# Moving the low-half weight splits of blocks 2 and 3 from the vector engine to GpSimd during the later layer norms

A Trainium2 kernel in raw Bass, reviewed for correctness before it was run.

## The reference

~~~python
import math
import jax
import jax.numpy as jnp
from jax import lax
import numpy as np
D_MODEL = 2048
BATCH = 1
SEQ = 256
DEPTH = 2
N_META = 16
HEAD_DIM = 64
SSM_WIDTH = D_MODEL // 2
SSM_GROUP = 16
SSM_GROUPS = SSM_WIDTH // SSM_GROUP
SSM_STATE = 64
FOX_WIDTH = D_MODEL // 4
FOX_HEADS = FOX_WIDTH // HEAD_DIM
DSA_WIDTH = D_MODEL - SSM_WIDTH - FOX_WIDTH
DSA_HEADS = DSA_WIDTH // HEAD_DIM
KV_RANK = D_MODEL // 16
IDX_HEADS = 16
IDX_DIM = 64
TOPK_MAX = 256
ROPE_THETA = 500000.0
ROT_DIM = HEAD_DIM // 4
D_FF = 11 * D_MODEL // 4
CONV_WIDTH = 3
Q_BLOCK = 128
LN_EPS = 1e-5
RMS_EPS = 1e-6
NEG_INF = -1e30
DT_MIN = 0.001
DT_MAX = 0.1
ALPHA = (2.0 * DEPTH) ** 0.25
BETA = (8.0 * DEPTH) ** -0.25
IN_SPLITS = (SSM_WIDTH, FOX_WIDTH, FOX_WIDTH, FOX_WIDTH, FOX_HEADS, DSA_WIDTH, KV_RANK,
             IDX_HEADS * IDX_DIM, IDX_DIM, IDX_HEADS)
IN_WIDTH = sum(IN_SPLITS)
SPLIT_POINTS = tuple(int(s) for s in np.cumsum(IN_SPLITS)[:-1])
GROUP_SPLIT_POINTS = (SSM_WIDTH, SSM_WIDTH + FOX_WIDTH)
kernel_name = 'hybrid_s5_fox_dsa_trunk'
def _layer_norm(x, g, b):
    xf = x.astype(jnp.float32)
    mu = jnp.mean(xf, axis=-1, keepdims=True)
    var = jnp.mean(jnp.square(xf - mu), axis=-1, keepdims=True)
    y = (xf - mu) * lax.rsqrt(var + LN_EPS) * g.astype(jnp.float32) + b.astype(jnp.float32)
    return y.astype(x.dtype)
def _rms_norm(x, g):
    xf = x.astype(jnp.float32)
    y = xf * lax.rsqrt(jnp.mean(jnp.square(xf), axis=-1, keepdims=True) + RMS_EPS) * g.astype(jnp.float32)
    return y.astype(x.dtype)
def _rope_tables(n):
    pos = jnp.arange(n, dtype=jnp.float32)
    inv_freq = ROPE_THETA ** (-jnp.arange(0, ROT_DIM, 2, dtype=jnp.float32) / ROT_DIM)
    ang = pos[:, None] * inv_freq[None, :]
    return jnp.cos(ang), jnp.sin(ang)
def _partial_rope(x, cos, sin):
    half = ROT_DIM // 2
    xr = x[..., :ROT_DIM].astype(jnp.float32)
    x1, x2 = xr[..., :half], xr[..., half:]
    c = cos[None, :, None, :]
    s = sin[None, :, None, :]
    rot = jnp.concatenate([x1 * c - x2 * s, x2 * c + x1 * s], axis=-1).astype(x.dtype)
    return jnp.concatenate([rot, x[..., ROT_DIM:]], axis=-1)
def _to_query_blocks(a, pad):
    a = jnp.pad(a, [(0, 0), (pad, 0)] + [(0, 0)] * (a.ndim - 2))
    a = a.reshape(a.shape[0], a.shape[1] // Q_BLOCK, Q_BLOCK, *a.shape[2:])
    return jnp.moveaxis(a, 1, 0)
def _from_query_blocks(o, pad):
    o = jnp.moveaxis(o, 0, 1)
    o = o.reshape(o.shape[0], o.shape[1] * o.shape[2], *o.shape[3:])
    return o[:, pad:]
def _query_positions(n, pad):
    kpos = jnp.arange(n, dtype=jnp.int32)
    qpos = jnp.concatenate([jnp.zeros((pad,), jnp.int32), kpos]).reshape(-1, Q_BLOCK)
    return kpos, qpos
def _complex_affine_combine(e1, e2):
    a1r, a1i, b1r, b1i = e1
    a2r, a2i, b2r, b2i = e2
    return (a1r * a2r - a1i * a2i,
            a1r * a2i + a1i * a2r,
            a2r * b1r - a2i * b1i + b2r,
            a2r * b1i + a2i * b1r + b2i)
def _s5_mixer(u, lam_re, lam_im, log_dt, b_re, b_im, c_re, c_im, d_skip, glu_w, glu_b):
    f32 = jnp.float32
    bsz, n, _ = u.shape
    uf = u.astype(f32)
    ug = uf.reshape(bsz, n, SSM_GROUPS, SSM_GROUP)
    lr, li = lam_re.astype(f32), lam_im.astype(f32)
    dt = jnp.exp(log_dt.astype(f32))[:, None]
    mag = jnp.exp(lr * dt)
    ab_re, ab_im = mag * jnp.cos(li * dt), mag * jnp.sin(li * dt)
    den = lr * lr + li * li
    nr, ni = ab_re - 1.0, ab_im
    zr = (nr * lr + ni * li) / den
    zi = (ni * lr - nr * li) / den
    br, bi = b_re.astype(f32), b_im.astype(f32)
    bb_re = zr[..., None] * br - zi[..., None] * bi
    bb_im = zr[..., None] * bi + zi[..., None] * br
    bu_re = jnp.einsum('gpc,btgc->btgp', bb_re, ug)
    bu_im = jnp.einsum('gpc,btgc->btgp', bb_im, ug)
    a_re = jnp.broadcast_to(ab_re, (1, n) + ab_re.shape)
    a_im = jnp.broadcast_to(ab_im, (1, n) + ab_im.shape)
    _, _, s_re, s_im = lax.associative_scan(_complex_affine_combine, (a_re, a_im, bu_re, bu_im), axis=1)
    y = (jnp.einsum('gcp,btgp->btgc', c_re.astype(f32), s_re)
         - jnp.einsum('gcp,btgp->btgc', c_im.astype(f32), s_im))
    y = y.reshape(bsz, n, SSM_WIDTH) + d_skip.astype(f32) * uf
    g = jax.nn.gelu(y)
    out = g * jax.nn.sigmoid(g @ glu_w.astype(f32) + glu_b.astype(f32))
    return out.astype(u.dtype)
def _fox_attention(q, k, v, f_logit, f_bias):
    f32 = jnp.float32
    bsz, n, h, dh = q.shape
    log_f = jax.nn.log_sigmoid(f_logit.astype(f32) + f_bias.astype(f32))
    cum = jnp.cumsum(log_f, axis=1)
    cum_k = jnp.transpose(cum, (0, 2, 1))
    pad = (-n) % Q_BLOCK
    kpos, qpos = _query_positions(n, pad)
    scale = dh ** -0.5
    def block(args):
        qb, cq, pq = args
        s = jnp.einsum('bqhd,bkhd->bhqk', qb, k, preferred_element_type=f32) * scale
        s = s + jnp.transpose(cq, (0, 2, 1))[..., None] - cum_k[:, :, None, :]
        s = jnp.where((kpos[None, :] <= pq[:, None])[None, None], s, NEG_INF)
        p = jax.nn.softmax(s, axis=-1)
        return jnp.einsum('bhqk,bkhd->bqhd', p.astype(v.dtype), v)
    out = lax.map(block, (_to_query_blocks(q, pad), _to_query_blocks(cum, pad), qpos))
    return _from_query_blocks(out, pad)
def _dsa_attention(q, k, v, iq, ik, iw, topk):
    f32 = jnp.float32
    bsz, n, h, dh = q.shape
    k_flat = k.reshape(bsz, n, h * dh)
    v_flat = v.reshape(bsz, n, h * dh)
    ikf = ik.astype(f32)
    pad = (-n) % Q_BLOCK
    kpos, qpos = _query_positions(n, pad)
    scale = dh ** -0.5
    bidx = jnp.arange(bsz)[:, None]
    def block(args):
        qb, iqb, iwb, pq = args
        logits = jnp.einsum('bqjd,bkd->bqjk', iqb.astype(f32), ikf) * (IDX_DIM ** -0.5)
        score = jnp.einsum('bqjk,bqj->bqk', jax.nn.relu(logits), iwb.astype(f32) * (IDX_HEADS ** -0.5))
        score = jnp.where((kpos[None, :] <= pq[:, None])[None], score, NEG_INF)
        _, idx = lax.top_k(score, topk)
        flat = idx.reshape(bsz, Q_BLOCK * topk)
        kg = k_flat[bidx, flat].reshape(bsz, Q_BLOCK, topk, h, dh)
        vg = v_flat[bidx, flat].reshape(bsz, Q_BLOCK, topk, h, dh)
        s = jnp.einsum('bqhd,bqkhd->bhqk', qb, kg, preferred_element_type=f32) * scale
        valid = (idx <= pq[None, :, None])[:, None]
        s = jnp.where(valid, s, NEG_INF)
        p = jax.nn.softmax(s, axis=-1)
        return jnp.einsum('bhqk,bqkhd->bqhd', p.astype(vg.dtype), vg)
    out = lax.map(block, (_to_query_blocks(q, pad), _to_query_blocks(iq, pad),
                          _to_query_blocks(iw, pad), qpos))
    return _from_query_blocks(out, pad)
def _mixer(h, cos, sin, topk, w_in, lam_re, lam_im, log_dt, b_re, b_im, c_re, c_im, d_skip,
           glu_w, glu_b, f_bias, kv_norm_g, w_kv_up, mix_norm_g, w_out):
    bsz, n, _ = h.shape
    proj = h @ w_in
    u, fq, fk, fv, ff, dq, ckv, iq, ik, iw = jnp.split(proj, SPLIT_POINTS, axis=-1)
    y_ssm = _s5_mixer(u, lam_re, lam_im, log_dt, b_re, b_im, c_re, c_im, d_skip, glu_w, glu_b)
    y_fox = _fox_attention(fq.reshape(bsz, n, FOX_HEADS, HEAD_DIM), fk.reshape(bsz, n, FOX_HEADS, HEAD_DIM),
                           fv.reshape(bsz, n, FOX_HEADS, HEAD_DIM), ff, f_bias)
    kv = _rms_norm(ckv, kv_norm_g) @ w_kv_up
    dk, dv = jnp.split(kv, 2, axis=-1)
    dq = _partial_rope(dq.reshape(bsz, n, DSA_HEADS, HEAD_DIM), cos, sin)
    dk = _partial_rope(dk.reshape(bsz, n, DSA_HEADS, HEAD_DIM), cos, sin)
    dv = dv.reshape(bsz, n, DSA_HEADS, HEAD_DIM)
    iq = _partial_rope(iq.reshape(bsz, n, IDX_HEADS, IDX_DIM), cos, sin)
    ik = _partial_rope(ik[:, :, None, :], cos, sin)[:, :, 0, :]
    y_dsa = _dsa_attention(dq, dk, dv, iq, ik, iw, topk)
    g_ssm, g_fox, g_dsa = jnp.split(mix_norm_g, GROUP_SPLIT_POINTS)
    y = jnp.concatenate([_rms_norm(y_ssm, g_ssm),
                         _rms_norm(y_fox.reshape(bsz, n, FOX_WIDTH), g_fox),
                         _rms_norm(y_dsa.reshape(bsz, n, DSA_WIDTH), g_dsa)], axis=-1)
    return y @ w_out
def _conv_ffn(h, w_up, conv_w, conv_b, w_down):
    a = h @ w_up
    c = a.shape[-1]
    a = lax.conv_general_dilated(a, conv_w[:, None, :].astype(a.dtype), window_strides=(1,),
                                 padding=[(CONV_WIDTH - 1, 0)],
                                 dimension_numbers=('NWC', 'WIO', 'NWC'),
                                 feature_group_count=c) + conv_b
    val, gate = jnp.split(a, 2, axis=-1)
    return (jax.nn.silu(gate) * val) @ w_down
def setup_inputs(seed: int = 0) -> dict:
    key = jax.random.key(seed)
    ks = jax.random.split(key, 32)
    f32 = jnp.float32
    L = DEPTH
    def nrm(k, shape, scale):
        return jax.random.normal(k, shape, f32) * scale
    x = nrm(ks[0], (BATCH, SEQ, D_MODEL), 1.0)
    meta_tokens = nrm(ks[1], (N_META, D_MODEL), 1.0)
    ln_in_g = 1.0 + nrm(ks[2], (D_MODEL,), 0.02)
    ln_in_b = nrm(ks[3], (D_MODEL,), 0.02)
    w_in = nrm(ks[4], (L, D_MODEL, IN_WIDTH), D_MODEL ** -0.5)
    n_idx = jnp.arange(SSM_STATE, dtype=f32)
    ssm_lam_re = -0.5 + nrm(ks[5], (L, SSM_GROUPS, SSM_STATE), 0.01)
    ssm_lam_im = jnp.pi * n_idx + nrm(ks[6], (L, SSM_GROUPS, SSM_STATE), 0.01)
    ssm_log_dt = jax.random.uniform(ks[7], (L, SSM_GROUPS), f32, math.log(DT_MIN), math.log(DT_MAX))
    b_scale = (2.0 * SSM_GROUP) ** -0.5
    ssm_b_re = nrm(ks[8], (L, SSM_GROUPS, SSM_STATE, SSM_GROUP), b_scale)
    ssm_b_im = nrm(ks[9], (L, SSM_GROUPS, SSM_STATE, SSM_GROUP), b_scale)
    c_scale = SSM_STATE ** -0.5
    ssm_c_re = nrm(ks[10], (L, SSM_GROUPS, SSM_GROUP, SSM_STATE), c_scale)
    ssm_c_im = nrm(ks[11], (L, SSM_GROUPS, SSM_GROUP, SSM_STATE), c_scale)
    ssm_d = nrm(ks[12], (L, SSM_WIDTH), 1.0)
    ssm_glu_w = nrm(ks[13], (L, SSM_WIDTH, SSM_WIDTH), SSM_WIDTH ** -0.5)
    ssm_glu_b = nrm(ks[14], (L, SSM_WIDTH), 0.02)
    fox_f_bias = jax.random.uniform(ks[15], (L, FOX_HEADS), f32, 2.0, 5.0)
    kv_norm_g = 1.0 + nrm(ks[16], (L, KV_RANK), 0.02)
    w_kv_up = nrm(ks[17], (L, KV_RANK, 2 * DSA_WIDTH), KV_RANK ** -0.5)
    mix_norm_g = 1.0 + nrm(ks[18], (L, D_MODEL), 0.02)
    w_out = nrm(ks[19], (L, D_MODEL, D_MODEL), BETA * D_MODEL ** -0.5)
    ln1_g = 1.0 + nrm(ks[20], (L, D_MODEL), 0.02)
    ln1_b = nrm(ks[21], (L, D_MODEL), 0.02)
    w_up = nrm(ks[22], (L, D_MODEL, 2 * D_FF), D_MODEL ** -0.5)
    conv_w = nrm(ks[23], (L, CONV_WIDTH, 2 * D_FF), CONV_WIDTH ** -0.5)
    conv_b = nrm(ks[24], (L, 2 * D_FF), 0.02)
    w_down = nrm(ks[25], (L, D_FF, D_MODEL), BETA * D_FF ** -0.5)
    ln2_g = 1.0 + nrm(ks[26], (L, D_MODEL), 0.02)
    ln2_b = nrm(ks[27], (L, D_MODEL), 0.02)
    return {'x': x, 'meta_tokens': meta_tokens, 'ln_in_g': ln_in_g, 'ln_in_b': ln_in_b, 'w_in': w_in,
            'ssm_lam_re': ssm_lam_re, 'ssm_lam_im': ssm_lam_im, 'ssm_log_dt': ssm_log_dt,
            'ssm_b_re': ssm_b_re, 'ssm_b_im': ssm_b_im, 'ssm_c_re': ssm_c_re, 'ssm_c_im': ssm_c_im,
            'ssm_d': ssm_d, 'ssm_glu_w': ssm_glu_w, 'ssm_glu_b': ssm_glu_b, 'fox_f_bias': fox_f_bias,
            'kv_norm_g': kv_norm_g, 'w_kv_up': w_kv_up, 'mix_norm_g': mix_norm_g, 'w_out': w_out,
            'ln1_g': ln1_g, 'ln1_b': ln1_b, 'w_up': w_up, 'conv_w': conv_w, 'conv_b': conv_b,
            'w_down': w_down, 'ln2_g': ln2_g, 'ln2_b': ln2_b}
def reference(x, meta_tokens, ln_in_g, ln_in_b, w_in, ssm_lam_re, ssm_lam_im, ssm_log_dt,
              ssm_b_re, ssm_b_im, ssm_c_re, ssm_c_im, ssm_d, ssm_glu_w, ssm_glu_b, fox_f_bias,
              kv_norm_g, w_kv_up, mix_norm_g, w_out, ln1_g, ln1_b, w_up, conv_w, conv_b,
              w_down, ln2_g, ln2_b):
    bsz, seq, _ = x.shape
    topk = min(TOPK_MAX, seq // 4)
    meta = jnp.broadcast_to(meta_tokens[None].astype(x.dtype), (bsz, N_META, D_MODEL))
    h = _layer_norm(jnp.concatenate([meta, x], axis=1), ln_in_g, ln_in_b)
    cos, sin = _rope_tables(seq + N_META)
    for l in range(DEPTH):
        m = _mixer(h, cos, sin, topk, w_in[l], ssm_lam_re[l], ssm_lam_im[l], ssm_log_dt[l],
                   ssm_b_re[l], ssm_b_im[l], ssm_c_re[l], ssm_c_im[l], ssm_d[l], ssm_glu_w[l],
                   ssm_glu_b[l], fox_f_bias[l], kv_norm_g[l], w_kv_up[l], mix_norm_g[l], w_out[l])
        h = _layer_norm(ALPHA * h + m, ln1_g[l], ln1_b[l])
        f = _conv_ffn(h, w_up[l], conv_w[l], conv_b[l], w_down[l])
        h = _layer_norm(ALPHA * h + f, ln2_g[l], ln2_b[l])
    return h[:, N_META:, :]
_drawn_inputs = setup_inputs
def setup_inputs(seed=0):
    import zlib
    import numpy as np
    out = dict(_drawn_inputs(seed))
    spreads = {}
    factors = {'ssm_lam_re': 8.0,
     'ssm_glu_b': 8.0,
     'kv_norm_g': 4.913,
     'mix_norm_g': 3.784,
     'conv_b': 4.173}
    for name, (base, spread) in spreads.items():
        noise = np.random.default_rng([zlib.crc32(name.encode()), seed]).standard_normal(out[name].shape)
        drawn = base * np.exp(spread * noise) if base else spread * noise
        out[name] = jnp.asarray(drawn.astype(out[name].dtype))
    for name, factor in factors.items():
        out[name] = (out[name] * factor).astype(out[name].dtype)
    return out
~~~

## The kernel before

This version passed the check below.

Parts that the change does not touch are left out, as marked.

~~~python
from contextlib import ExitStack
import concourse.bass as bass
import numpy as np
from concourse import mybir
F32 = mybir.dt.float32
F32R = mybir.dt.float32r
ALU = mybir.AluOpType
ACT = mybir.ActivationFunctionType
AX_X = mybir.AxisListType.X
P = 128
D_MODEL, SEQ, N_META, DEPTH = 2048, 256, 16, 2
NT = SEQ + N_META
HEAD = 64
SSM_W, GROUP, STATE = D_MODEL // 2, 16, 64
HEADS = 8
KV_RANK = 128
IDX_HEADS = 16
TOPK = min(256, SEQ // 4)
D_FF = 11 * D_MODEL // 4
ALPHA = (2.0 * DEPTH) ** 0.25
LN_EPS, RMS_EPS = 1e-5, 1e-6
NEG = -1e30
HALF_PI = 1.5707963
TAKEN = -3e38
SCALE = HEAD ** -0.5
TWO_PI_LOW = 6.283185
ROUND = 12582912.0
DT = D_MODEL // P
FT = D_FF // P
UT = SSM_W // P
ST = SSM_W // GROUP * STATE // P
MASK_T = 96
QT = [(s, min(MASK_T, NT - s)) for s in range(0, NT, MASK_T)]
NQ = len(QT)
KB = 4
SLOTS = 4
PHASES = {"in": (15, DT // KB, 1), "glu": (4, UT // KB, 4), "late": (2, DT // KB, 2), "gated": (8, UT // KB, 4),
          "fox": (8, 1, 1), "out": (8, 1, 8), "up": (FT, DT // KB, 2), "down": (8, FT // KB, 8)}
SPLIT = ("in", "glu", "late", "gated", "fox", "out", "up", "down")
RAMP = (8, 5)
BLOCKS_PER_LAYER = sum(g * b for g, b, _ in PHASES.values())
GROUPS_PER_LAYER = sum(g for p, (g, _, _) in PHASES.items() if p != "in")
SPLIT_PER_LAYER = sum(PHASES[p][0] * PHASES[p][1] for p in SPLIT)
def first_block(layer, phase):
    names = list(PHASES)
    return layer * BLOCKS_PER_LAYER + sum(PHASES[n][0] * PHASES[n][1] for n in names[:names.index(phase)])
def first_group(layer, phase):
    names = list(PHASES)[1:]
    return layer * GROUPS_PER_LAYER + sum(PHASES[n][0] for n in names[:names.index(phase)])
def first_split(layer, phase):
    return layer * SPLIT_PER_LAYER + sum(PHASES[n][0] * PHASES[n][1] for n in SPLIT[:SPLIT.index(phase)])
def first_low(layer, phase):
# ... lines 53 to 56 left out
CH = 4
NJ = NT // CH
PW = CH + 1
TILES_IN = 2 * PHASES["in"][0]
BLOCKS_IN = 2 * TILES_IN
WIDE = 4
WOVEN = 2 * WIDE
FIRST_BLOCKS = [0, 4, 1, 5, 2, 3, 6, 7]
AHEAD = 5
IN_ORDER = [(t, b) for b in range(2) for t in range(WIDE)] + [(t, b) for t in range(WIDE, TILES_IN) for b in range(2)]
STEPS = 2 * UT + 1
# ... lines 68 to 73 left out
ROPE_STEPS = {6: (0,), 7: (1, 2), 8: (3, 4), 9: (5, 6), 10: (7, 8), 13: (9,), 14: (10,), 15: (11, 12)}
ROPES = 17
LATE_ROPES = {9: 13, 10: 14, 17: 15, 18: 16}
MS_STEP = 6
KV_STEPS = {11: (0, 1), 12: (2, 3), 13: (4, 5), 14: (6, 7)}
GATE_STEP, FORMS_STEP, CUM_STEP = 8, 11, 12
SIDE = ([("rope", 0), ("ms", 0)] + [("rope", r) for r in range(1, 9)] + [("kv", t) for t in range(4)] +
        [("rope", 9), ("kv", 4), ("kv", 5), ("rope", 10), ("kv", 6), ("kv", 7), ("rope", 11), ("rope", 12)])
GELU_PARTS = {STEPS - 2: (0, UT // 2), STEPS - 1: (UT // 2, UT - 1)}
def side_bank(kind, n):
    return 2 + SIDE.index((kind, n)) % 2
CHUNKS = DT // 2
PIVOT = 4
EARLY = 6
NORM_PARTS = 1 + (DT - EARLY) // 2
SQ_DOWN = 12
SQ_PLACE = {3: 6, 4: 8, 5: 10, 6: 2, 7: 6}
LAST_T0 = (N_META - 2, N_META)
UNITS = 2 * HEADS * NQ
# ... lines 93 to 99 left out
S_BANKS = (4, 5, 3)
V_BANKS = (4, 5, 7, 4, 5, 7)
Y_BANKS = (2, 2, 2, 4, 5, 6)
GATE_NORM = 3
GATED_FROM = 16
FOX_NORM = UNITS // 2 + 3
DRAIN_PARTS = {UNITS: range(0, 2), UNITS + 1: range(2, 3), UNITS + 2: range(3, 4)}
# ... lines 107 to 111 left out
CONST = {}
# ... lines 113 to 117 left out
CONST_COLS = _at
PARAM = {}
# ... lines 120 to 126 left out
PARAM_COLS = _at
DECAY_COLS = PARAM["ln_in_g"][0]
def hybrid_trunk(nc, x, stream, consts, params, ssm_b, ssm_c, w_kv, out):
    with ExitStack() as ctx:
        def sem(name):
            return ctx.enter_context(nc.semaphore(name))
# ... lines 133 to 161 left out
        assert e <= nc.sbuf_usable_end, (e, nc.sbuf_usable_end)
        end = nc.sbuf_usable_end
        sq_first, e = place("sq_first", [P, DT, NT], at=high)
        first_pivot, _ = place("first_pivot", [P, NT], at=e)
        sq_down, sq_down_end = place("sq_down", [P, SQ_DOWN, NT], at=w_lo_end)
        small, e = place("small", [P, 20, ST], at=w_lo_end)
        flat, e = place("flat", [P, 4, ST, PW], at=e)
        assert e <= sq_down_end <= end, (e, end)
        proj, e = place("proj", [P, 36, NT], at=high)
        kv, e = place("kv", [P, 8, NT], at=e)
        y_lo = [place("gated_lo", [P, UT, NT], F32R, at=e)[0], place("attended_lo", [P, UT, NT], F32R, at=high)[0]]
        in_lo = [place("in_lo_a", [P, SLOTS // 2, KB, 2 * P], F32R, at=e)[0]]
        yssm, e = place("yssm", [P, UT, NT], at=e)
        gated_w = [place(f"gated_w{b}", [P, KB, 2 * P], F32R, at=a)[0] for b, a in enumerate(
            (high + 4 * NT * IQ0, high + 4 * NT * IQ0 + 4 * KB * 2 * P, high + 4 * NT * FV0, e))]
        wkv, e = place("wkv", [P, 1024], at=e)
        cst, e = place("cst", [P, CONST_COLS], at=e)
        ident_r, e = place("ident_r", [P, MASK_T], F32R, at=e)
        causal_r, e = place("causal_r", [P, MASK_T], F32R, at=e)
        sel_r, e = place("sel_r", [P, 2 * HEADS], F32R, at=e)
        mixer_end = e
        sq_out, _ = place("sq_out", [P, DT, NT], at=mixer_end)
        v_tok, e = place("v_tok", [P, 2, NQ, 512], at=mixer_end)
        y_tok, e = place("y_tok", [P, 2, NQ, 512], at=e)
        gate_sq, _ = place("gate_sq", [P, UT, NT], at=e - UT * NT * 4)
        work, e2 = place("work", [P, 2, NQ, NT], at=e)
        probs, e2 = place("probs", [P, 3, NT], at=e2)
        pt, e2 = place("pt", [P, 2, NQ, MASK_T], at=e2)
        relu, e2 = place("relu", [P, 4, NT], at=e2)
        dsa_bias, e = place("dsa_bias", [P, NQ, NT], F32R, at=e2)
        top8, e = place("top8", [P, NQ, 8], at=e)
        iw_tok, e = place("iw_tok", [P, NQ, 32], at=e)
        stat, e = place("stat", [P, 5, 8], at=e)
        attention_end = e
        y_at = (end - DT * NT * 4) // 32 * 32
        assert e <= y_at and w_lo_end <= y_at
        y_hi, _ = place("y_hi", [P, DT, NT], F32R, at=y_at)
        u_lo, e = place("u_lo", [P, UT, NT], F32R, at=attention_end)
        assert e <= y_at
        glu_w = [gated_w[3]] + [place(f"glu_w{b}", [P, KB, 2 * P], F32R, at=a)[0] for b, a in enumerate(
            (high + 4 * NT * FV0, high + 4 * NT * 36 + 4 * NT * 4))]
        b_st, e = place("b_st", [P, UT, 2, 4, GROUP], at=mixer_end)
        c_st, e = place("c_st", [P, UT, 2, 4, GROUP], at=e)
        abp, e = place("abp", [P, CH, 2, 4, 2 * GROUP], at=e)
        cap, e = place("cap", [P, 2, 2, 4, PW, 2 * GROUP], at=e)
        kexp, e = place("kexp", [P, CH, 4, 2 * GROUP], at=e)
        more_lo, e = place("in_lo_b", [P, SLOTS // 2, KB, 2 * P], F32R, at=e)
        in_lo.append(more_lo)
        abt, e = place("abt", [P, CH, 2, P], at=e)
        rot, e = place("rot", [P, 3, 4, 2, NJ], at=e)
        table, e = place("table", [P, 4, 4, NJ], at=e)
        turns, e = place("turns", [P, 2, 4, NJ], at=e)
        decay, e = place("decay", [P, 4, 2 * NJ], at=e)
        states, e = place("states", [P, 4, 2, NJ], at=e)
        terms, e = place("terms", [P, 2, 8, PW, GROUP], at=max(e, y_at))
        fgate, e = place("fgate", [8, 2, NT], at=e)
        side, e = place("side", [P, 2, NT], at=max(e, y_at + UT * NT * 4))
        cum, e = place("cum", [P, NT], F32R, at=e)
        a_re, e = place("a_re", [P, UT, 2, 4, PW], at=max(e, sq_down_end))
        a_im, e = place("a_im", [P, UT, 2, 4, PW], at=e)
        angle, e = place("angle", [P, ST, PW], at=e)
        mag, e = place("mag", [P, ST, PW], at=e)
        z_re, e = place("z_re", [P, ST], at=e)
        z_im, e = place("z_im", [P, ST], at=e)
        assert e <= end, (e, end)
        ps = ctx.enter_context(nc.psum_tensor("ps", [P, 8, 512], F32))
        def const(name, rows=P, cols=None):
# ... lines 229 to 240 left out
        def group_done(n, g):
            return first_group((n - 1) // 2, "out" if n % 2 else "down") + g + 3
        def w_low(phase, slot):
            if phase == "in":
                return in_lo[slot // 2][:, slot % 2, :, :]
            if phase == "glu":
                return glu_w[slot][:, :, :]
            return gated_w[slot][:, :, :] if phase in ("late", "gated", "fox", "out") else w_lo[:, slot, :, :]
        def rope_bank(r):
            return side_bank("rope", r) if r < 13 else 2
        def param(name, at, n=1, rows=P):
            o = PARAM[name][0] + at
            return par[0:rows, o:o + n]
        w_loaded = [sem(f"w_loaded{s}") for s in range(SLOTS)]
        block_used = sem("block_used")
        hi_made, in_lo_made, lo_made = sem("hi_made"), sem("in_lo_made"), sem("lo_made")
        psum_free, in_read = sem("psum_free"), sem("in_read")
        x_loaded = [sem(f"x_loaded{c}") for c in range(4)]
        decay_loaded, folded = sem("decay_loaded"), sem("folded")
        par_loaded, mix_loaded, ones_made = sem("par_loaded"), sem("mix_loaded"), sem("ones_made")
        mean_made, centered, squared, var_made, dev_made = (sem(n) for n in (
            "mean_made", "centered", "squared", "var_made", "dev_made"))
        first_sum, pivot_made, spread_made, mean_summed = sem("first_sum"), sem("pivot_made"), sem("spread_made"), sem("mean_summed")
        h_summed, sq_summed, scaled = sem("h_summed"), sem("sq_summed"), sem("scaled")
        h_made, xhi_made, xlo_made = sem("h_made"), sem("xhi_made"), sem("xlo_made")
        dt_made, freq_made, trig_made, c_made = (sem(n) for n in ("dt_made", "freq_made", "trig_made", "c_made"))
        turns_made, table_made, abs_made, zeroed = (sem(n) for n in ("turns_made", "table_made", "abs_made", "zeroed"))
        abp_made, abt_mm, abt_made, cap_made, k_mm, kexp_made, skip_made = (sem(n) for n in (
            "abp_made", "abt_mm", "abt_made", "cap_made", "k_mm", "kexp_made", "skip_made"))
        p_made, p_read, s_made, y_mm, y_read = (sem(n) for n in ("p_made", "p_read", "s_made", "y_mm", "y_read"))
        gelu_made, uhi_made, ulo_made, sig_made, glu_made, glu_sq, glu_ms, glu_sd, ymul = (sem(n) for n in (
            "gelu_made", "uhi_made", "ulo_made", "sig_made", "glu_made", "glu_sq", "glu_ms", "glu_sd", "ymul"))
        glu_summed = sem("glu_summed")
        rot_made, roped = sem("rot_made"), sem("roped")
        ckv_sq, ckv_ms, ckv_sd, ckv_normed, kv_mm, kv_made = (sem(n) for n in (
            "ckv_sq", "ckv_ms", "ckv_sd", "ckv_normed", "kv_mm", "kv_made"))
        f_neg, f_exp, f_ln, cum_made = sem("f_neg"), sem("f_exp"), sem("f_ln"), sem("cum_made")
        vt_made, fox_v_made, dsa_v_made = sem("vt_made"), sem("fox_v_made"), sem("dsa_v_made")
        iwt_made, iw_made = sem("iwt_made"), sem("iw_made")
        idx_mm, idx_relu, idx_used, bias_made = sem("idx_mm"), sem("idx_relu"), sem("idx_used"), sem("bias_made")
        score_made, max_made, prob_made, ptr_made, pt_made, o_made, den_made, o_read = (sem(n) for n in (
            "score_made", "max_made", "prob_made", "ptr_made", "pt_made", "o_made", "den_made", "o_read"))
        ysq, ysd, ynorm, yt_mm, yt_made = (sem(n) for n in ("ysq", "ysd", "ynorm", "yt_mm", "yt_made"))
        yhi_made, ylo_made = sem("yhi_made"), sem("ylo_made")
        cpar_made, conv_a, conv1_made, gate_made = sem("cpar_made"), sem("conv_a"), sem("conv1_made"), sem("gate_made")
        prod_made, ghi_made, g_made = sem("prod_made"), sem("ghi_made"), sem("g_made")
        dve_step = sem("dve_step")
        stored = sem("stored")
        block = ctx.enter_context(nc.Block())
        @block.sync
        def _(sp):
            for c in range(4):
                sp.dma_start(h[:, 4 * c:4 * c + 4, :], x[:, 4 * c:4 * c + 4, :]).then_inc(x_loaded[c], 16)
                if c == 0:
                    sp.dma_start(par[:, 0:DECAY_COLS], params[:, 0:DECAY_COLS]).then_inc(decay_loaded, 16)
            for b in range(SLOTS):
                sp.dma_start(raw[:, b, :, :], stream[b].rearrange("p (k m) -> p k m", k=KB)).then_inc(w_loaded[b], 16)
            sp.dma_start(par[:, DECAY_COLS:PARAM_COLS], params[:, DECAY_COLS:PARAM_COLS]).then_inc(par_loaded, 16)
            for l in range(DEPTH):
                mixer, gates = (first_block(l, p) + SLOTS for p in ("in", "glu"))
                end_at = min(first_block(l + 1, "in") + SLOTS, DEPTH * BLOCKS_PER_LAYER)
                for first, last, free, count in ((mixer, gates, in_lo_made, first_low(l, "in")),
                                                 (gates, end_at, lo_made, first_low(l, "glu"))):
                    with sp.Fori(0, (last - first) // SLOTS) as it:
                        for b in range(SLOTS):
                            src = stream[bass.ds(it * SLOTS + (first + b), 1), :, :].rearrange("a p (k m) -> p (a k) m", k=KB)
                            sp.wait_ge(free, it * SLOTS + (count + b + 1))
                            sp.dma_start(raw[:, b, :, :], src).then_inc(w_loaded[b], 16)
            for c in range(4):
                sp.wait_ge(h_made, CHUNKS * 2 * DEPTH + 2 * (c + 1))
                sp.dma_start(out[:, 4 * c:4 * c + 4, :], h[:, 4 * c:4 * c + 4, :]).then_inc(stored, 16)
            sp.wait_ge(stored, 64)
        @block.gpsimd
        def _(pool):
            nc.gpsimd.memset(ones[:, :], 1.0).then_inc(ones_made, 1)
            for l in range(DEPTH):
                if l:
                    pool.wait_ge(mean_made, 2 * l + 1)
                else:
                    pool.wait_ge(par_loaded, 16)
                pool.dma_start(cst[:, :], consts).then_inc(mix_loaded, 16)
                pool.dma_start(wkv[:, :], w_kv[l]).then_inc(mix_loaded, 16)
                pool.dma_start(b_st[:, :, :, :, :], ssm_b[l]).then_inc(mix_loaded, 16)
                pool.dma_start(c_st[:, :, :, :, :], ssm_c[l]).then_inc(mix_loaded, 16)
                nc.gpsimd.memset(abp[:, :, :, :, :], 0.0).then_inc(zeroed, 1)
                nc.gpsimd.memset(cap[:, :, :, :, :, :], 0.0).then_inc(zeroed, 1)
                nc.gpsimd.memset(kexp[:, :, :, :], 0.0).then_inc(zeroed, 1)
                if l == DEPTH - 1:
                    nc.gpsimd.memset(proj[:, IQ0:IQ0 + 8, 0:LAST_T0[0]], 0.0).then_inc(zeroed, 1)
                    nc.gpsimd.memset(proj[:, FQ0:FQ0 + 8, 0:LAST_T0[0]], 0.0).then_inc(zeroed, 1)
        @block.tensor
        def _(pe):
            def query_t0(l):
                return LAST_T0[0] if l == DEPTH - 1 else 0
            def products(l, phase, rhs, ready, t0=0, wide=None):
                groups, blocks, body = PHASES[phase]
                b0, g0 = first_block(l, phase), first_group(l, phase)
                s0 = first_low(l, phase)
                with ExitStack() as loop:
                    it = loop.enter_context(pe.Fori(1, groups // body)) if groups > body else 0
                    for g in range(body):
                        pe.wait_ge(psum_free, it * body + g0 + g + 1)
                        for b in range(blocks):
                            n = g * blocks + b
                            slot = (b0 + n) % SLOTS
                            pe.wait_ge(lo_made, it * (body * blocks) + (s0 + n + 1))
                            banks = out_banks(phase, g)
                            if wide:
                                wide_block(phase, slot, b, banks.start, blocks * KB, wide, ready if g == 0 else None, t0)
                            else:
                                split_block(phase, slot, b, banks, blocks * KB, rhs, ready if ready and g == 0 else None, t0)
                        if phase != "up" and g == 2:
                            pe.wait_ge(h_summed, 2 * (2 * l + (phase == "down")) + 2)
                            for k in range(2):
                                mm = pe.matmul(ps[:, 4, 0:NT], ones[:, :], hsum[:, k, :], start=k == 0, stop=k == 1)
                            mm.then_inc(pivot_made, 1)
            def split_block(phase, slot, b, banks, tiles, rhs, ready=None, t0=0, part=range(KB)):
                lo_w = w_low(phase, slot)
                for kk in part:
                    k = b * KB + kk
# ... lines 361 to 363 left out
                    for j in range(2):
                        acc = ps[:, banks.start + banks.step * j, t0:NT]
                        cols = slice(j * P, j * P + P)
                        pe.matmul(acc, lo_w[:, kk, cols], hi, start=k == 0, stop=False)
                        pe.matmul(acc, w_hi[:, slot, kk, cols], lo, start=False, stop=False)
                        mm = pe.matmul(acc, w_hi[:, slot, kk, cols], hi, start=False, stop=k == tiles - 1)
                if KB - 1 in part:
                    mm.then_inc(block_used, 1)
            def wide_block(phase, slot, b, bank, tiles, both, ready, t0):
                lo_w, n = w_low(phase, slot), NT - t0
                for kk in range(KB):
                    k = b * KB + kk
# ... lines 376 to 384 left out
            def first_blocks(l, phase, places, lows, t0=0):
                sets = [(n, FIRST_BLOCKS[n] // KB, (first_block(l, phase) + n) % SLOTS) for n in places]
                b = FIRST_BLOCKS[places[0]] % KB
                for kk in range(KB):
                    k = b * KB + kk
                    if k % 2 == 0:
                        pe.wait_ge(xlo_made, CHUNKS * (2 * l + (phase == "up")) + k // 2 + 1)
                    for n, p, slot in sets:
                        if kk == 0:
# ... lines 394 to 405 left out
            def first_norm_sums():
# ... lines 407 to 410 left out
                pe.wait_ge(x_loaded[0], 16)
                pe.matmul(ps[:, 4, 0:NT], ones[:, :], h[:, 0, :], start=True, stop=True).then_inc(first_sum, 1)
                unread_products(RAMP[1])
                for k in range(DT):
# ... lines 415 to 417 left out
                mm.then_inc(mean_made, 1)
                pe.wait_ge(sq_summed, 1)
                for k in range(2):
                    mm = pe.matmul(ps[:, 6, 0:NT], ones[:, :], sq_first[:, k, :], start=k == 0, stop=k == 1)
                mm.then_inc(var_made, 1)
            def layer_norm_sums(n):
# ... lines 424 to 433 left out
                for i, k in enumerate((last, last + 1, 0, 1)):
                    if i == 0:
                        pe.wait_ge(squared, squared_by(n, NORM_PARTS - 1))
                    elif i == 2:
                        pe.wait_ge(sq_summed, n + 1)
                    mm = pe.matmul(ps[:, 6, 0:NT], ones[:, :], squares_of(n)[:, k, :], start=i == 0, stop=i == 3)
                mm.then_inc(var_made, 1)
# ... lines 441 to 479 left out
            def in_blocks(l, blocks):
                for n in blocks:
# ... lines 482 to 491 left out
                    if b == 0:
                        pe.wait_ge(in_read, l * TILES_IN + (t - 1 if t >= WIDE + 2 else t - WIDE + 1))
                    pe.wait_ge(in_lo_made, first_low(l, "in") + n + 1)
                    lo_w, hi_w = (w.rearrange("p k (j c) -> p (k j) c", j=2) for w in (w_low("in", slot), w_hi[:, slot, :, :]))
                    t0 = query_t0(l) if IQ0 <= t < IQ0 + 8 or FQ0 <= t < FQ0 + 4 else 0
# ... lines 497 to 514 left out
            def side_products(l, step, half):
# ... lines 516 to 522 left out
                if step == MS_STEP and half == 1:
                    side_free(l, "ms", 0)
                    pe.wait_ge(ckv_sq, l + 1)
                    pe.matmul(ps[:, side_bank("ms", 0), 0:NT], ones[:, :], side[:, 1, :], start=True, stop=True).then_inc(ckv_ms, 1)
                if half < len(kvs):
                    t = kvs[half]
# ... lines 529 to 532 left out
            def fox_block(l, n, part=range(KB)):
                if n:
                    pe.wait_ge(psum_free, first_group(l, "fox") + n + 1)
                else:
                    pe.wait_ge(prob_made, l * UNITS + UNITS - 2)
                    pe.wait_ge(yt_made, 6 * l + NQ)
                    pe.wait_ge(ylo_made, 4 * l + 3)
                pe.wait_ge(lo_made, first_low(l, "fox") + n + 1)
                split_block("fox", (first_block(l, "fox") + n) % SLOTS, 0, out_banks("fox", n), KB,
                            lambda k: (y_hi[:, UT + k, :], y_lo[1][:, k, :]), None, query_t0(l), part)
            def late_half(l, n):
                g, b = n // 8, n // 2 % 4
                if n % 8 == 0:
                    pe.wait_ge(psum_free, first_group(l, "late") + 2 * g + 1)
                pe.wait_ge(lo_made, first_low(l, "late") + n // 2 + 1)
                split_block("late", (first_block(l, "late") + n // 2) % SLOTS, b, out_banks("late", 0), DT, x_parts, None, query_t0(l),
                            range(2 * (n % 2), 2 * (n % 2) + 2))
            def gated_half(l, n):
                g, b = n // 4, n // 2 % 2
                if n % 4 == 0:
                    pe.wait_ge(psum_free, first_group(l, "gated") + g + 2)
                pe.wait_ge(lo_made, first_low(l, "gated") + n // 2 + 1)
                split_block("gated", (first_block(l, "gated") + n // 2) % SLOTS, b, out_banks("gated", 0), UT, lambda k: (y_hi[:, k, :], y_lo[0][:, k, :]),
                            (lambda k: (ylo_made, 4 * l + k // 4 + 1)) if n < 4 else None, query_t0(l),
# ... lines 557 to 627 left out
            def gate_half(l, i):
# ... lines 629 to 631 left out
                if part == 0:
                    pe.wait_ge(lo_made, first_low(l, "glu") + n + 1)
                if i in (0, 2):
                    pe.wait_ge(ulo_made, 2 * l + i // 2 + 1)
# ... lines 636 to 657 left out
            for l in range(DEPTH):
# ... lines 659 to 738 left out
                layer_norm_sums(ln)
                pe.wait_ge(psum_free, first_group(l, "up") + 2)
                for places in ((0, 1), (2, 3), (4,), (5,), (6,), (7,)):
                    first_blocks(l, "up", places, lo_made, query_t0(l))
# ... lines 743 to 747 left out
        def _(act):
            def cast(l, phase, n, loop=0):
# ... lines 750 to 752 left out
                if b >= SLOTS:
                    act.wait_ge(block_used, loop + (b - SLOTS + 1))
                act.activation(w_hi[:, slot, :, :], raw[:, slot, :, :], ACT.Copy).then_inc(hi_made, 1)
            def layer_norm(n, gain, shift, following=None):
                if n == 0:
# ... lines 758 to 799 left out
            for l in range(DEPTH):
                ln = 2 * l + 1
                def read_tile(n):
                    t = IN_ORDER[n][0]
                    bank = t if t < WIDE else t % 2
                    act.wait_ge(block_used, first_block(l, "in") + (n + 1 if n >= WOVEN else 6 if n < 6 else 8))
                    dst, src = proj[:, t, :], ps[:, bank, 0:NT]
                    if t < U0 + UT:
# ... lines 808 to 847 left out
                def high_gelu(half):
# ... lines 849 to 851 left out
                    act.wait_ge(gelu_made, 3 * l + (1 if half == 0 else 3))
                    act.activation(y_hi[:, 4 * half:4 * half + 4, :], proj[:, U0 + 4 * half:U0 + 4 * half + 4, :], ACT.Copy).then_inc(uhi_made, 1)
                def read_fox_values():
                    for n in range(NQ):
# ... lines 856 to 899 left out
                def gate_out(g):
                    if g < 4:
                        act.wait_ge(block_used, first_block(l, "glu") + 2 * (g + 1))
                        for j in range(2):
                            sg = act.activation(yssm[:, 2 * g + j, :], ps[:, 2 * (g % 2) + j, 0:NT], ACT.Sigmoid,
# ... lines 905 to 950 left out
                def high_part(c):
# ... lines 952 to 955 left out
                    src = yssm[:, 4 * c:4 * c + 4, :] if c < 2 else proj[:, 4 * c - 8:4 * c - 4, :]
                    act.activation(y_hi[:, 4 * c:4 * c + 4, :], src, ACT.Copy).then_inc(yhi_made, 1)
                for n in range(UNITS + 3):
                    if n < UNITS:
# ... lines 960 to 966 left out
                    if n in (7, 15):
                        g = n // 8
                        act.wait_ge(block_used, first_block(l, "late") + 4 * (g + 1))
                        t = slice(LAST_T0[0] if l == DEPTH - 1 else 0, NT)
                        act.activation(proj[:, DQ0 + 2 * g:DQ0 + 2 * g + 2, t], ps[:, 0:2, t], ACT.Copy, scale=SCALE).then_inc(psum_free, 1)
# ... lines 972 to 1017 left out
                def convolve(g, odd, i=0):
# ... lines 1019 to 1026 left out
                    woven = 2 if isinstance(i, int) and i + g == 0 else 0
                    act.wait_ge(block_used, i * 4 + (first_block(l, "up") + 4 * (g + 1) + woven))
                    for j in range(2):
                        act.activation(conv[:, odd, j, :], ps[:, 2 * odd + j, 0:NT], ACT.Identity,
                                       bias=cpar[:, odd, j:j + 1], scale=cpar[:, odd, 2 + j:3 + j]).then_inc(conv_a, 1)
                    act.wait_ge(psum_free, i + (first_group(l, "up") + g + 3))
                    act.activation(gate[:, odd, :], conv[:, odd, 1, :], ACT.Silu).then_inc(gate_made, 1)
                def par_t(at):
# ... lines 1035 to 1066 left out
        def _(dve):
# ... lines 1068 to 1075 left out
            def spread(ap, n):
                return ap.unsqueeze(1).to_broadcast([ap.shape[0], n, ap.shape[1]])
            def low_part(l, phase, n, loop=0):
                b = first_block(l, phase) + n
                slot = b % SLOTS
                dve.wait_ge(hi_made, loop + (first_split(l, phase) + n + 1))
                dve.tensor_tensor(w_low(phase, slot), raw[:, slot, :, :], w_hi[:, slot, :, :].bitcast(F32),
                                  ALU.subtract).then_inc(in_lo_made if phase == "in" else lo_made, 1)
            def first_norm_stats():
                dve.wait_ge(first_sum, 1)
# ... lines 1086 to 1096 left out
                after()
                dve.tensor_tensor(sq_first[:, 0:2, :], sq_first[:, 0:2, :], sq_first[:, 2:4, :], ALU.add).then_inc(sq_summed, 1)
            def take_pivot(n):
                dve.wait_ge(pivot_made, n)
# ... lines 1101 to 1119 left out
            def fold_squares(n, part):
# ... lines 1121 to 1133 left out
                if part == 4:
                    made.then_inc(sq_summed, 1)
                elif n % 2 == 0:
                    made.then_inc(folded, 1)
                else:
                    sums["square"] = mark(made)
            def layer_norm(n, low_parts=None):
                if n == 0:
                    first_norm_stats()
                    for b in range(2):
                        low_part(*low_parts, b)
                elif low_parts and n % 2 == 0:
                    low_part(*low_parts, 0)
                shift, shift_sq = squares_of(n)[:, 4, :], squares_of(n)[:, 5, :]
                dve.wait_ge(sq_summed, n + 1)
                dve.wait_ge(mean_made, n + 1)
                mark(dve.tensor_scalar(shift, ps[:, 5, 0:NT], -1.0 / D_MODEL, None, ALU.mult))
# ... lines 1151 to 1159 left out
                def low_x(c):
                    dve.wait_ge(xhi_made, CHUNKS * n + c + 1)
                    t = slice(2 * c, 2 * c + 2)
                    dve.tensor_tensor(x_lo[:, t, :], h[:, t, :], x_hi[:, t, :].bitcast(F32), ALU.subtract).then_inc(xlo_made, 1)
                dve.wait_ge(var_made, n + 1)
                after()
                dve.scalar_tensor_tensor(out=rstd[:, :], in0=ps[:, 6, 0:NT], scalar=1.0 / D_MODEL, in1=shift_sq,
                                         op0=ALU.mult, op1=ALU.subtract).then_inc(spread_made, 1)
                shifted = unshift(0)
                dve.wait_ge(dev_made, n + 1)
                mark(dve.reciprocal(rstd[:, :], rstd[:, :]))
                after()
                scale(0, shifted)
                if n == 2 * DEPTH:
                    for c in range(1, CHUNKS, 2):
                        chunks = min(2, CHUNKS - c)
                        shifted = unshift(c, chunks)
                        for k in range(c, c + chunks):
                            scale(k, shifted)
                    return
                scale(1, unshift(1))
                low_x(0)
                if n:
                    low_part(*low_parts, 1)
                scale(2, unshift(2))
                low_x(1)
                scale(3, unshift(3))
                low_x(2)
                low_part(*low_parts, 2)
                low_part(*low_parts, 3)
                scale(4, unshift(4))
                low_x(3)
                low_part(*low_parts, 4)
                scale(5, unshift(5))
                low_x(4)
                scale(6, unshift(6))
                low_x(5)
                low_part(*low_parts, 5)
                scale(7, unshift(7))
                low_x(6)
                low_x(7)
                low_part(*low_parts, 6)
                low_part(*low_parts, 7)
            def residual(l, phase, g):
                blocks = PHASES[phase][1]
                banks = out_banks(phase, 0 if phase == "gated" else g)
                dve.wait_ge(block_used, first_block(l, phase) + blocks * (g + 1))
                t0 = LAST_T0[phase == "down"] if l == DEPTH - 1 else 0
                h2, t = h[:, 2 * g:2 * g + 2, :], slice(t0, NT)
                acc = ps[:, banks, t]
                if t0 and phase in ("gated", "down"):
                    mark(dve.tensor_scalar(h2[:, :, 0:t0], x_lo[:, 2 * g:2 * g + 2, 0:t0].bitcast(F32), ALPHA, None, ALU.mult))
                    after()
                if phase == "out" and g < 3:
# ... lines 1214 to 1229 left out
            def before_down(l, g):
                h2, hi, lo = (x[:, 2 * g:2 * g + 2, :] for x in (h, x_hi, x_lo))
                dve.wait_ge(block_used, first_block(l, "down") + 1)
                mark(dve.scalar_tensor_tensor(out=h2, in0=hi.bitcast(F32), scalar=1.0, in1=lo.bitcast(F32), op0=ALU.mult, op1=ALU.add))
                after()
# ... lines 1235 to 1238 left out
            def after_down(l, g):
                bank = 2 * (g % 2)
                dve.wait_ge(block_used, first_block(l, "down") + PHASES["down"][1] * (g + 1))
                h2, t0 = h[:, 2 * g:2 * g + 2, :], LAST_T0[1] if l == DEPTH - 1 else 0
                n = NT - t0
# ... lines 1244 to 1258 left out
            def turns_of(l, m):
# ... lines 1260 to 1268 left out
                after()
                dve.tensor_tensor(turns[:, 0, :, :], turns[:, 0, :, :], turns[:, 1, :, :], ALU.subtract).then_inc(turns_made, 1)
            def tripled(ap, count, axis):
                shape = list(ap.shape)
# ... lines 1273 to 1402 left out
            for l in range(DEPTH):
# ... lines 1404 to 1431 left out
                def side_work(step, half):
# ... lines 1433 to 1455 left out
                    if step == CUM_STEP and half == 1:
# ... lines 1457 to 1464 left out
                        for r in (32, 96):
                            dve.tensor_tensor(cum[r:r + 8, :], fe, cum[0:8, :].bitcast(F32), ALU.subtract).then_inc(cum_made, 1)
                def lows(step, pos):
                    for n in blocks_at(step, pos):
                        if n + 4 < BLOCKS_IN:
                            low_part(l, "in", n + 4)
                def low_gelu(half):
                    dve.wait_ge(uhi_made, 2 * l + half + 1)
                    t = slice(4 * half, 4 * half + 4)
                    dve.tensor_tensor(u_lo[:, t, :], proj[:, U0 + 4 * half:U0 + 4 * half + 4, :], y_hi[:, t, :].bitcast(F32),
                                      ALU.subtract).then_inc(ulo_made, 1)
                def low_gate(n):
                    dve.wait_ge(hi_made, first_split(l, "glu") + n + 1)
                    if n >= 3:
                        dve.wait_ge(block_used, first_block(l, "glu") + n - 2)
                    slot = (first_block(l, "glu") + n) % SLOTS
                    dve.tensor_tensor(w_low("glu", n % 3), raw[:, slot, :, :], w_hi[:, slot, :, :].bitcast(F32),
                                      ALU.subtract).then_inc(lo_made, 1)
                for step in range(STEPS):
                    m, live = step // 2, step // 2 < UT
# ... lines 1485 to 1607 left out
                def low_y(c):
                    dve.wait_ge(yhi_made, 4 * l + c + 1)
                    src = yssm[:, 4 * c:4 * c + 4, :] if c < 2 else proj[:, 4 * c - 8:4 * c - 4, :]
                    dve.tensor_tensor(y_lo[c // 2][:, 4 * (c % 2):4 * (c % 2) + 4, :], src, y_hi[:, 4 * c:4 * c + 4, :].bitcast(F32),
                                      ALU.subtract).then_inc(ylo_made, 1)
                for n in range(UNITS + 2):
                    if n < UNITS:
# ... lines 1615 to 1711 left out
                def convolve(g, odd, i=0):
# ... lines 1713 to 1733 left out
                    dve.wait_ge(ghi_made, i + n + 1)
                    dve.tensor_tensor(lo, pr_, hi.bitcast(F32), ALU.subtract).then_inc(g_made, 1)
                convolve(0, 0)
                for n in range(8, 12):
# ... lines 1738 to 1789 left out
def constants():
# ... lines 1791 to 1810 left out
    put("time", np.tile(np.arange(NT) - NT // 2, (P, 1)))
    put("causal", np.where(np.arange(MASK_T)[None, :] <= np.arange(MASK_T)[:, None], 0.0, NEG))
    sel = np.zeros((P, 2 * HEADS))
    put("later", np.tile(np.arange(2 * NJ) % NJ > 0, (P, 1)))
# ... lines 1815 to 1818 left out
def lay_out(i):
# ... lines 1820 to 1846 left out
    put("powers", np.tile(np.arange(PW), (P, 1)))
# ... lines 1848 to 1859 left out
def kernel(**inputs):
# ... lines 1861 to 1864 left out
    aps = {n: nc.dram_tensor(n, a.shape, F32, kind="ExternalInput").ap() for n, a in arrays.items()}
    out = nc.dram_tensor("out", (P, DT, NT), F32, kind="ExternalOutput").ap()
# ... lines 1867 to 1871 left out
~~~

## The change

During every layer norm after the first except the last, the vector engine is the busy engine, yet it also computes the low halves of the next phase's first weight blocks. The change gives blocks 2 and 3 of the following "in" or "up" phase to the idle GpSimd engine, which signals `pool_low`. The vector engine then waits for that signal and issues a one-column copy into a new scratch tile `passed`. That copy carries the usual increment of `in_lo_made` or `lo_made`, so every consumer's count stays as it was.

~~~diff
--- before.py
+++ after.py
@@ -192,11 +192,12 @@
         top8, e = place("top8", [P, NQ, 8], at=e)
         iw_tok, e = place("iw_tok", [P, NQ, 32], at=e)
         stat, e = place("stat", [P, 5, 8], at=e)
         attention_end = e
-        y_at = (end - DT * NT * 4) // 32 * 32
+        y_at = (end - DT * NT * 4) // 32 * 32 - 32
         assert e <= y_at and w_lo_end <= y_at
-        y_hi, _ = place("y_hi", [P, DT, NT], F32R, at=y_at)
+        y_hi, e = place("y_hi", [P, DT, NT], F32R, at=y_at)
+        passed, _ = place("passed", [P, 1], at=e)
         u_lo, e = place("u_lo", [P, UT, NT], F32R, at=attention_end)
         assert e <= y_at
         glu_w = [gated_w[3]] + [place(f"glu_w{b}", [P, KB, 2 * P], F32R, at=a)[0] for b, a in enumerate(
             (high + 4 * NT * FV0, high + 4 * NT * 36 + 4 * NT * 4))]
@@ -261,8 +262,9 @@
         mean_made, centered, squared, var_made, dev_made = (sem(n) for n in (
             "mean_made", "centered", "squared", "var_made", "dev_made"))
         first_sum, pivot_made, spread_made, mean_summed = sem("first_sum"), sem("pivot_made"), sem("spread_made"), sem("mean_summed")
         h_summed, sq_summed, scaled = sem("h_summed"), sem("sq_summed"), sem("scaled")
+        pool_low = sem("pool_low")
         h_made, xhi_made, xlo_made = sem("h_made"), sem("xhi_made"), sem("xlo_made")
         dt_made, freq_made, trig_made, c_made = (sem(n) for n in ("dt_made", "freq_made", "trig_made", "c_made"))
         turns_made, table_made, abs_made, zeroed = (sem(n) for n in ("turns_made", "table_made", "abs_made", "zeroed"))
         abp_made, abt_mm, abt_made, cap_made, k_mm, kexp_made, skip_made = (sem(n) for n in (
@@ -311,12 +313,19 @@
                 sp.dma_start(out[:, 4 * c:4 * c + 4, :], h[:, 4 * c:4 * c + 4, :]).then_inc(stored, 16)
             sp.wait_ge(stored, 64)
         @block.gpsimd
         def _(pool):
+            def low_pair(l, phase):
+                for n in (2, 3):
+                    b = first_block(l, phase) + n
+                    pool.wait_ge(hi_made, first_split(l, phase) + n + 1)
+                    nc.gpsimd.tensor_tensor(w_low(phase, b % SLOTS), raw[:, b % SLOTS, :, :], w_hi[:, b % SLOTS, :, :].bitcast(F32),
+                                            ALU.subtract).then_inc(pool_low, 1)
             nc.gpsimd.memset(ones[:, :], 1.0).then_inc(ones_made, 1)
             for l in range(DEPTH):
                 if l:
                     pool.wait_ge(mean_made, 2 * l + 1)
+                    low_pair(l, "in")
                 else:
                     pool.wait_ge(par_loaded, 16)
                 pool.dma_start(cst[:, :], consts).then_inc(mix_loaded, 16)
                 pool.dma_start(wkv[:, :], w_kv[l]).then_inc(mix_loaded, 16)
@@ -327,8 +336,10 @@
                 nc.gpsimd.memset(kexp[:, :, :, :], 0.0).then_inc(zeroed, 1)
                 if l == DEPTH - 1:
                     nc.gpsimd.memset(proj[:, IQ0:IQ0 + 8, 0:LAST_T0[0]], 0.0).then_inc(zeroed, 1)
                     nc.gpsimd.memset(proj[:, FQ0:FQ0 + 8, 0:LAST_T0[0]], 0.0).then_inc(zeroed, 1)
+                pool.wait_ge(sq_summed, 2 * l + 2)
+                low_pair(l, "up")
         @block.tensor
         def _(pe):
             def query_t0(l):
                 return LAST_T0[0] if l == DEPTH - 1 else 0
@@ -1184,10 +1195,15 @@
                 scale(2, unshift(2))
                 low_x(1)
                 scale(3, unshift(3))
                 low_x(2)
-                low_part(*low_parts, 2)
-                low_part(*low_parts, 3)
+                if n:
+                    for b in (2, 3):
+                        dve.wait_ge(pool_low, 2 * (n - 1) + b - 1)
+                        dve.tensor_copy(passed[:, :], ones[:, 0:1]).then_inc(in_lo_made if low_parts[1] == "in" else lo_made, 1)
+                else:
+                    low_part(*low_parts, 2)
+                    low_part(*low_parts, 3)
                 scale(4, unshift(4))
                 low_x(3)
                 low_part(*low_parts, 4)
                 scale(5, unshift(5))
~~~

## The check

The check is the build for the chip, then a run in the instruction-level simulator with its race detector on. The run must end, and the outputs must be finite and agree with the reference within bounds. The ways it can end:

A. it passes
B. a data race: two accesses to the same memory (SBUF, PSUM or DRAM) that nothing orders, a PSUM bank conflict among them
C. a semaphore race: a wait that different increments can meet, or an increment or clear that is not ordered with a wait and can change what the wait sees
D. deadlock or hang: instructions wait on each other for ever, whether the build finds the cycle, the simulator stops, or the run times out
E. NaN or inf turns up in an output or on the way
F. wrong values: finite, but they differ from the reference by more than the check allows
G. a read of memory that was never written or still holds another tile's data, or an access out of bounds
H. the build refuses the kernel: no space, an operand or instruction that the hardware rules do not allow, or a check of the builder such as low-precision accumulation
I. the chip stops the program with an error

## The review, before the run

**Counts on `pool_low`.** GpSimd issues the pairs in the order (0,"up"), (1,"in"), (1,"up"), reaching 1-2, 3-4 and 5-6. The vector engine waits for `2 * (n - 1) + b - 1`. That gives 1, 2 for n=1; 3, 4 for n=2; and 5, 6 for n=3. Norm 0 keeps its own `low_part` calls, and norm 4 returns before this code. The counts match.

**Counts on `in_lo_made` and `lo_made`.** Each copy replaces one `low_part` increment at the same program position, and the vector engine remains the only incrementer. The PE waits and the sync engine's `sp.wait_ge(free, ...)` see the same numbers.

**Operands of the GpSimd subtract.** `pool.wait_ge(hi_made, first_split(l, phase) + n + 1)` is the wait `low_part` used. It covers the load of `raw` and the cast into `w_hi`. A layer has 60+8+8+16+8+8+176+88 = 372 blocks and "up" starts at block 108. Both are multiples of 4, so the pair always uses slots 2 and 3. All operands are [128, 4, 256].

**Reuse of `raw`, `w_hi` and the low buffer.** A `raw` reload waits on a count that includes the copy, and the copy waited on `pool_low`. A new cast into `w_hi` waits on `block_used`; PE reaches it only after the low-half count. Both chains include GpSimd.

**Earlier write into `in_lo_b` (slots 2, 3 of "in").** GpSimd does not wait for `var_made`, only `mean_made` 3 and `hi_made`. `in_lo_b` covers `mixer_end`+24576 to +32768. The gated activations there were read by PE before the mean matmul.

The squares of norm 2 start at `w_lo_end`. If the hi and lo gated activations (2 × 44 × 1088 = 95744 bytes) and `w_lo` (16384) both sit above `high`, that is at least `high`+112128. `in_lo_b` ends near `high`+94272 plus the constants, so the two look disjoint. The omitted lines prevent an exact check.

**Earlier write into `w_lo` for "up".** The old mixer data there belongs to ACT, DVE and PE. `sq_summed` 2l+2 orders DVE. `hi_made` orders ACT and, through its `block_used` wait, PE. `sq_out` ends at `mixer_end`+17408, below that area.

**Deadlock.** The second layer's constant loads and memsets now follow `low_pair(1, "in")`. That pair needs only casts from norm 2, and the vector engine waited for those casts at the same point before. `sq_summed` is raised by the folds before the norm body. No cycle found in the code shown.

**Placement.** `passed` sits at `y_at`+17408, inside the 32 bytes freed at the end. The setup chain ends by about `y_at`+17152 at most (`sq_down_end` ≤ `y_at`+13056, then 4096 bytes), so nothing overlaps it. The rebinding of `e` is harmless because `u_lo` restarts at `attention_end`. Moving `y_at` down 32 bytes could trip `assert e <= y_at` if SBUF were packed to the last bytes. That cannot be computed from what is shown.

**Engine rules and numerics.** All operands are in SBUF, so the PSUM ban in the Trainium skill's "GPSIMD Engine Reference" does not apply. The arithmetic is the same fp32 subtract. The float32r output on GpSimd is new for this kernel and is a small build risk. `ones` was set long before and is read only.

**Least trusted place.** The two copies both write `passed` with no semaphore between the writes; only the vector queue's order separates them. Nothing reads `passed`, and same-engine writes issue in order. The Trainium skill's "VectorE: DVE Perf Modes" page warns about same-engine read-after-write, which does not occur here. A detector that demanded a wait for write-after-write would object.

Chances: A 70%, B 13%, C 3%, D 3%, E 1%, F 2%, G 1%, H 6%, I 1%.

Forecast: A.

## The result

The version failed with a data race.

~~~text
RaceCondition: Single-core race (core 0)
WRITE(passed_98) without proper synchronization with prior op WRITE(passed_98) which is DVE instruction #792, but this WRITE is only synchronized with DVE instructions through #789.
Prior Instruction I-18699 : DVE TensorCopy wait:S[pool_low]>=1 out=[dt.float32@passed_98_set:[[1, 128], [1, 1]]] in=[dt.float32@ones_p_54_set:[[128, 128], [1, 1]]]  update:S[lo_made]++1
Current Instruction I-18701 : DVE TensorCopy wait:S[pool_low]>=2 out=[dt.float32@passed_98_set:[[1, 128], [1, 1]]] in=[dt.float32@ones_p_54_set:[[128, 128], [1, 1]]]  update:S[lo_made]++1
~~~

## The repair

A later version passed the same check. Against the failing version:

~~~diff
--- before.py
+++ after.py
@@ -190,19 +190,19 @@
         relu, e2 = place("relu", [P, 4, NT], at=e2)
         dsa_bias, e = place("dsa_bias", [P, NQ, NT], F32R, at=e2)
         top8, e = place("top8", [P, NQ, 8], at=e)
         iw_tok, e = place("iw_tok", [P, NQ, 32], at=e)
         stat, e = place("stat", [P, 5, 8], at=e)
         attention_end = e
         y_at = (end - DT * NT * 4) // 32 * 32 - 32
         assert e <= y_at and w_lo_end <= y_at
         y_hi, e = place("y_hi", [P, DT, NT], F32R, at=y_at)
-        passed, _ = place("passed", [P, 1], at=e)
+        passed, _ = place("passed", [P, 8], at=e)
         u_lo, e = place("u_lo", [P, UT, NT], F32R, at=attention_end)
         assert e <= y_at
         glu_w = [gated_w[3]] + [place(f"glu_w{b}", [P, KB, 2 * P], F32R, at=a)[0] for b, a in enumerate(
             (high + 4 * NT * FV0, high + 4 * NT * 36 + 4 * NT * 4))]
         b_st, e = place("b_st", [P, UT, 2, 4, GROUP], at=mixer_end)
         c_st, e = place("c_st", [P, UT, 2, 4, GROUP], at=e)
         abp, e = place("abp", [P, CH, 2, 4, 2 * GROUP], at=e)
         cap, e = place("cap", [P, 2, 2, 4, PW, 2 * GROUP], at=e)
         kexp, e = place("kexp", [P, CH, 4, 2 * GROUP], at=e)
@@ -1193,19 +1193,19 @@
                 if n:
                     low_part(*low_parts, 1)
                 scale(2, unshift(2))
                 low_x(1)
                 scale(3, unshift(3))
                 low_x(2)
                 if n:
                     for b in (2, 3):
                         dve.wait_ge(pool_low, 2 * (n - 1) + b - 1)
-                        dve.tensor_copy(passed[:, :], ones[:, 0:1]).then_inc(in_lo_made if low_parts[1] == "in" else lo_made, 1)
+                        dve.tensor_copy(passed[:, 2 * n + b - 4:2 * n + b - 3], ones[:, 0:1]).then_inc(in_lo_made if low_parts[1] == "in" else lo_made, 1)
                 else:
                     low_part(*low_parts, 2)
                     low_part(*low_parts, 3)
                 scale(4, unshift(4))
                 low_x(3)
                 low_part(*low_parts, 4)
                 scale(5, unshift(5))
                 low_x(4)
                 scale(6, unshift(6))
~~~

## Which parts matter

Each of these was run through the same check:

- only the part of the repair at lines 199 to 199 (from `passed, _ = place("passed", [P, 1], at=e)`) of the failing version: was refused by the build ("AssertionError: tensor_copy free size mismatch: AP[0] has 8 elements per partition, AP[1] has 1 elements per partition /   line 1883, in kernel: hybrid_trunk(nc, **aps, out=out) /   line 1077, in hybrid_trunk: @block.vector")
- only the part of the repair at lines 1202 to 1202 (from `dve.tensor_copy(passed[:, :], ones[:, 0:1]).then_inc(in_lo_made if low`) of the failing version: was refused by the build ("IndexError: slice (Some(1), Some(2), None) for dimension 1 is out of range [0, 1] for [128, 1] /   line 1883, in kernel: hybrid_trunk(nc, **aps, out=out) /   line 1077, in hybrid_trunk: @block.vector")

## Why

**The fault.** These lines cause it:

`for b in (2, 3):`
`dve.wait_ge(pool_low, 2 * (n - 1) + b - 1)`
`dve.tensor_copy(passed[:, :], ones[:, 0:1]).then_inc(in_lo_made if low_parts[1] == "in" else lo_made, 1)`

`passed` was placed as `[P, 1]`, so both trips write the same four bytes in every partition. The message prints one access pattern for both instructions: `passed_98_set:[[1, 128], [1, 1]]`.

The printed waits identify the trip. For n=1 the wait values are 2·0+2−1 = 1 and 2·0+3−1 = 2, which match `wait:S[pool_low]>=1` and `wait:S[pool_low]>=2`. The semaphore is `lo_made`, so the phase is "up". This is the first norm that takes the new branch.

**Why nothing orders the two writes.** The second copy waits only for `pool_low` to reach 2. GpSimd raises that from its subtract for block 3, which in `low_pair` waits only on `hi_made`. Before the pair stands `pool.wait_ge(sq_summed, 2 * l + 2)`, which the vector engine raises before its two copies. Nothing shown makes the block 3 subtract wait for the first copy, directly or through the casts behind `hi_made`, and the message agrees, so `pool_low` can reach 2 before that copy has run. The second wait therefore proves nothing about the first copy.

The first copy's own increment goes to `lo_made`, and the vector engine does not wait on it before the second copy. For these two copies on the vector engine, the detector accepts a completed wait as order, not position in the queue. It finds the prior write at DVE instruction #792 and this one "only synchronized with DVE instructions through #789". Which wait carries the order as far as #789 cannot be read off, because the bodies of `scale`, `unshift`, `mark` and `after` are left out.

**The repair.** The placement becomes `passed, _ = place("passed", [P, 8], at=e)`. The copy writes `passed[:, 2 * n + b - 4:2 * n + b - 3]`. For n = 1, 2, 3 and b = 2, 3 the columns are 0, 1, 2, 3, 4 and 5. All six copies now have their own bytes, so no two of them conflict.

The repair adds no ordering. It removes the shared destination, and that is enough, because no code shown reads `passed`. It is a cure rather than a mask: no overlapping pair of copies remains for the checker to overlook.

Eight columns take 32 bytes. `y_hi` takes 16·272·4 = 17408 bytes and `y_at` ends in `- 32`, so the wider tile still fits below `end`.

**The parts.** Neither half builds alone. With only the wider tile, `passed[:, :]` has 8 elements against 1. With only the new slice, the 1:2 slice (n=1, b=3) is out of range for [128, 1]. The two lines are one repair. Those runs stopped in the build, so they say nothing further about the race.

The rest of the change is the same in the version that passed: the `pool_low` counts, the GpSimd subtracts and their waits, and the 32-byte move of `y_at`.

**Not settled.** The tool stopped at the n=1 pair. Whether the copies of different norms would also have been reported on a shared column is not shown. A completion wait between the two copies of a pair should also order that pair (not run).

## On a chip

Harm on a chip is unlikely, and here it seems to be only the checker that objects: both copies write the same 1.0 from `ones`, and no code shown reads `passed`, so either order leaves the same bytes and the copies' increments still follow their own waits. This rests on the code. The Trainium skill's "VectorE: DVE Perf Modes" page measures stale same-engine read-after-write without a semaphore, and nothing shown measures write-after-write on the vector engine.

## The review in hindsight

The review found the exact place and the exact mechanism. It wrote that "The two copies both write `passed` with no semaphore between the writes; only the vector queue's order separates them", and it added that a detector demanding a wait would object. It then chose A at 70% and left B at 13%.

The step that went wrong is resting the forecast on "Nothing reads `passed`, and same-engine writes issue in order." The sentence is sound, but it answers whether the values could be wrong. The check includes a race detector, which asks whether a wait orders two accesses to the same bytes. The review named that risk but judged it more likely that queue order would satisfy the detector, and gave no evidence for that.

The shown code gave a reason to doubt it. At several shown places where the vector engine appears to touch its own recent output again, the kernel puts `mark` and `after()` between, which look like a completion wait (their bodies are left out), as in `mark(dve.reciprocal(rstd[:, :], rstd[:, :]))` followed by `after()`. The two `low_part` calls that the copies replaced wrote different slots, so this spot had needed no such wait before.

One further question would have confirmed that no wait orders the copies: can `pool_low` reach 2 before the first copy has run? `low_pair` waits on nothing from that copy, so it can. Whether the detector counts queue order would still have been a judgement. The counts on `pool_low`, `in_lo_made` and `lo_made` and the placement of `passed` were worked out correctly, and the float32r output on GpSimd raised no objection.

## What to carry to other kernels

When an instruction is added only to carry a semaphore increment, treat its dummy destination as a real buffer: two such writes on the vector engine to the same bytes need a completion wait or an explicit drain between them, or separate bytes. Queue order on the vector engine did not satisfy this race detector, even for writes of equal values that nothing reads. A wait on another engine's semaphore proves nothing about an earlier instruction of the waiting engine unless that increment follows the instruction's completion, directly or through a chain of waits.
